# Transformer block: three mixed branches, attention, and a gated feed-forward layer

A Trainium2 kernel in Tile, and a series of changes to it. Each change is traced through the code, then its result is given.

In the large projections each fp32 operand is split into a rounded `hi` part and a remainder `lo`, and matmuls on both parts accumulate in PSUM. Three branches are gated and mixed, then projected through `wt_o`; a loop over `NFT` feature tiles fills `gh` and `gl`, and two `Pair` objects compute the down projection. There, `quad` multiplies two feature tiles with seven products instead of eight, from weight sums that `weight_sums` stored earlier in the DRAM tile `made` (`Y` steps) or that are formed on the spot (`Q` steps). The strings `FIRST` and `SECOND` give the order of the steps, and all `K` steps but the last two place weights for the end in slots of the tags `gh` and `gl`. Data dependencies and slot releases are tracked automatically, while `fixed` and `in_line` additionally queue each operation behind the previous one on its engine.

## The inputs

The reference program's inputs, by name, type and shape:

~~~text
x: float32 [1, 256, 2048]
norm_mix_pre: float32 [1, 2048]
norm_mix_post: float32 [1, 2048]
norm_ffn_pre: float32 [1, 2048]
norm_ffn_post: float32 [1, 2048]
w_in: float32 [1, 2048, 12848]
conv_a_w: float32 [1, 31, 1024]
conv_a_b: float32 [1, 1024]
ln_a_g: float32 [1, 1024]
ln_a_b: float32 [1, 1024]
w_a_out: float32 [1, 1024, 2048]
ln_b_g: float32 [1, 1024]
ln_b_b: float32 [1, 1024]
sg_w: float32 [1, 8, 128, 128]
sg_b: float32 [1, 8, 128]
w_b_out: float32 [1, 1024, 2048]
cmp_pe_k: float32 [1, 32, 64]
cmp_w1_k: float32 [1, 32, 64, 256]
cmp_w2_k: float32 [1, 256, 64]
cmp_pe_v: float32 [1, 32, 64]
cmp_w1_v: float32 [1, 32, 64, 256]
cmp_w2_v: float32 [1, 256, 64]
w_c_out: float32 [1, 1024, 2048]
w_o: float32 [1, 2048, 2048]
w_up: float32 [1, 2048, 11264]
ffn_conv_w: float32 [1, 3, 11264]
ffn_conv_b: float32 [1, 11264]
w_down: float32 [1, 5632, 2048]
~~~

## The kernel

This version passes the check below. Parts that the changes do not touch are left out, as marked.

~~~python
from collections import deque
from contextlib import ExitStack
import concourse.bass as bass
import concourse.tile as tile
from concourse import mybir
from concourse._compat import with_exitstack
F32 = mybir.dt.float32
R = mybir.dt.float32r
AF = mybir.ActivationFunctionType
ALU = mybir.AluOpType
AX = mybir.AxisListType
PSUM = bass.MemoryType.PSUM
D = 2048
T = 256
KT = 16
FF = 5632
NFT = FF // 128
EPS = 1e-6
EARLY = [(0, 1), (2, 3), (4, 5), (6, 7), (8, 9), (11, 12), (13, 14), (15, 16), (17, 18), (19, 20)]
LATE = [(22, 23), (24, 25)]
PLAIN = [*range(26, 33), 10, 21, *range(33, NFT)]
PAIRS = EARLY + LATE
FIRST = "PPYPPPYLYPPYLYPPPPYPYYPPPYYPYPYPPP"
SECOND = "PPPRRRRYWPWYPYWPYWGYPYPYPYKPPKYPPYPPPBYYKK"
MADE = [(p, j) for p, steps in enumerate((FIRST, SECOND)) for j, c in enumerate(c for c in steps if c in "QY") if c == "Y"]
BA, BB, BC, BG = 2100, 2200, 2200, 2500
PR = 1000
WARM = [512] * 12 + [128] * 2
S1, S2, S3 = 6, 12, 14
TINY = 1e-30
NEG = -1e30
C_NMP, C_NFP, C_CW, C_CB, C_LG, C_LB, C_PK, C_PV, C_FW, C_FB = 0, 16, 32, 280, 288, 296, 304, 320, 336, 600
N_FP = 688
K_MK, K_CA, K_C1, K_BM, K_KM, K_RJ, K_ID, K_END = 0, 256, 288, 320, 448, 512, 516, 644
@with_exitstack
def block(ctx: ExitStack, tc: tile.TileContext, x, xf, fp, cst, rows, sgw, w1, w2, wf_a, wt_bv, wf_bu, wf_c,
          wt_vs, wf_q, wt_g, wt_p, wt_o, wf_up, wt_dn, wt_dq, out):
    nc = tc.nc
    V, S, PE, G = nc.vector, nc.scalar, nc.tensor, nc.gpsimd
    PZ = ctx.enter_context(tc.tile_pool(name="pz", bufs=1))
    P0 = ctx.enter_context(tc.tile_pool(name="p0", bufs=1))
    PH_ctx = ExitStack()
    PH = PH_ctx.enter_context(tc.tile_pool(name="ph", bufs=1, side="right"))
    PS = ctx.enter_context(tc.tile_pool(name="ps", bufs=4, space=PSUM))
    marks = set()
    PB = {}
    def banks(single, double):
        if PB:
            PB["ctx"].close()
        PB["ctx"] = ctx.enter_context(ExitStack())
        PB["pool"] = PB["ctx"].enter_context(tc.tile_pool(name=f"pb{single}{len(marks)}", bufs=single, space=PSUM))
        PB["double"] = double
    def bank(shape, name):
        return PB["pool"].tile(shape, F32, tag="bg", name=name)
    def two_banks(shape, name):
        return PB["pool"].tile(shape, F32, tag="bg2", bufs=PB["double"], name=name)
    def row(i0, n):
        return bass.AP(tensor=rows.tensor, offset=rows.offset + i0, ap=[[0, 128], [1, n]])
    bg = deque()
    debt = [0.0]
    def pump(ns):
        debt[0] = min(debt[0], 0.0) + ns if not bg else debt[0] + ns
        while bg and debt[0] > 0:
            try:
                debt[0] -= next(bg[0])
            except StopIteration:
                bg.popleft()
    uid = [0]
    behind = []
    def fetch(src, n):
        uid[0] += 1
        raw = P0.tile([128, 1024], F32, tag="wraw", bufs=5, name=f"wraw{uid[0]}")
        fetched[0] = nc.sync.dma_start(raw[:, :n], src).ins
        return raw
    fetched = [None]
    def rests(name):
        return P0.tile([128, 1152], R, tag="wlo", bufs=4, name=name)
    def spread(k):
        return k % 8 * 128 + (0, 16, 20)[(k > 0) + (k == KT - 1)]
    def split2(raw):
        hi = P0.tile([128, 1024], R, tag="whi", bufs=4, name="s" + raw.name)
        lo = rests("r" + raw.name)[:, 0:1024]
        for c in (slice(0, 512), slice(512, 1024)):
            with chained():
                a = S.activation(hi[:, c], raw[:, c], AF.Copy)
                v = V.tensor_sub(lo[:, c], raw[:, c], hi[:, c].bitcast(F32))
            chain[:] = [a.ins, v.ins]
        return hi, lo
    chain = []
    def chained():
        order = ExitStack()
        for ins in chain:
            order.enter_context(tc.issue_after(ins))
        return order
    def piece(src, n, into=None, first=None):
# ... lines 96 to 99 left out
        else:
            hi = P0.tile([128, 1024], R, tag="whi", bufs=4, name=f"whi{uid[0]}")
# ... lines 102 to 114 left out
    def apart(lo, raw, hi, first, do=None):
        for a, b, to in ((0, 128, 0), (128, 1024, 144)) if first else ((0, 896, 16), (896, 1024, 916)):
            x = (lo[:, to:to + b - a], raw[:, a:b], hi[:, a:b].bitcast(F32))
            if do:
                do(V, V.tensor_sub, *x)
            else:
                V.tensor_sub(*x)
    def granule(src, feat=False):
        return [piece(src[:, a:a + 1024], 1024, first=not a if feat else None) for a in (0, 1024)]
    def ftile(src, mov):
        hs = granule(src, True)
        ps = PS.tile([128, 2, T], F32, tag="acc", name=f"ps{uid[0]}")
        mm_f(ps, hs, mov)
        return ps
    def mm_f(ps, ws, mov):
        for run in lumps(ps, ws, mov):
            run()
    def lumps(ps, ws, mov, t=None):
        ts = slice(0, T) if t is None else slice(t * 128, t * 128 + 128)
        n = 8 * len(ws)
        m = 8 if n > 8 else 7
        def h(ks):
            for k in ks:
                c = (k % 8) * 128
                ins = PE.matmul(ps[:, :, ts], lhsT=ws[k // 8][0][:, c:c + 128], rhs=mov[:, k, :, ts],
                                start=(k == 0 and not t), stop=(k == n - 1), skip_group_check=t is not None).ins
            return ins
        def l(ks):
            for k in ks:
                c = spread(k)
                ins = PE.matmul(ps[:, 1, ts], lhsT=ws[k // 8][1][:, c:c + 128], rhs=mov[:, k, 0, ts], start=False,
                                stop=False, skip_group_check=True).ins
            return ins
        return [lambda: h(range(m)), lambda: l(range(n)), lambda: h(range(m, n))]
    pe_last = [None]
    def in_line(work, *args):
        with tc.issue_after(pe_last[0]):
            pe_last[0] = work(*args)
    def mm_t(ps, xh, xl, hi, lo, first, last):
        PE.matmul(ps, lhsT=xh, rhs=hi, start=first, stop=False)
        PE.matmul(ps, lhsT=xh, rhs=lo, start=False, stop=False)
        return PE.matmul(ps, lhsT=xl, rhs=hi, start=False, stop=last).ins
    def until(name):
        while name not in marks:
            try:
                debt[0] -= next(bg[0])
            except StopIteration:
                bg.popleft()
    def mark(name):
        marks.add(name)
        yield 0
    T1 = {}
    def fsum(ps, dst, scale=1.0, rb=None):
        t1 = T1["pool"].tile([128, T], F32, tag="q", bufs=T1["bufs"], name=f"t1_{uid[0]}")
        with tc.high_priority(offset=int(PR)):
            S.activation(t1, ps[:, 1], AF.Copy)
            V.tensor_add(t1 if rb is not None else dst, ps[:, 0], t1)
            if rb is not None:
                V.scalar_tensor_tensor(dst, t1, scale, rb, op0=ALU.mult, op1=ALU.mult)
    act_last = [None]
    def rsqrt(pool, var, n, nm):
        if n == T:
            y, t = q1("rsy" + nm), q1("rst" + nm)
        else:
            y = pool.tile([128, n], F32, tag=f"rs_y{n}", bufs=2, name="rsy" + nm)
            t = pool.tile([128, n], F32, tag=f"rs_t{n}", bufs=2, name="rst" + nm)
        act_last[0] = S.activation(y, var, AF.Sqrt).ins
        V.reciprocal(y, y)
        V.tensor_mul(t, y, y)
        V.scalar_tensor_tensor(t, t, -0.5, var, op0=ALU.mult, op1=ALU.mult)
        V.scalar_tensor_tensor(y, t, 1.5, y, op0=ALU.add, op1=ALU.mult)
        return y
    fps = PZ.tile([128, N_FP], F32, name="fps")
    idn = PH.tile([128, 128], F32, name="idn")
    P1c = ExitStack()
    P1 = P1c.enter_context(tc.tile_pool(name="p1", bufs=1))
    T1["pool"], T1["bufs"] = P1, 12
    def q1(name, shape=(128, T)):
        return P1.tile(list(shape), F32, tag="q", bufs=12, name=name)
    def s16(pool, shape, dt, name):
        return pool.tile(shape, dt, tag="s16", bufs=1 if pool is P0 else 3, name=name)
    def s8(shape, dt, name):
        return P1.tile(shape, dt, tag="s8", bufs=4, name=name)
    xt = s16(P1, [128, KT, T], F32, "xt")
    raws = []
    def xin(a, b, queue=nc.sync):
        with ExitStack() as after:
            if a >= 4:
                after.enter_context(tc.issue_after(fetched[0]))
            fetched[0] = queue.dma_start(xt[:, a:b], xf[:, a:b]).ins
    xin(0, 1, S)
    S.dma_start(fps[:, 0:C_CW], fp[:, 0:C_CW])
    xin(1, 2, S)
    raws.append(fetch(wt_bv[0, :, 0:512], 512))
# ... lines 209 to 214 left out
    warm = PZ.tile([128, 1], F32, name="warm")
# ... lines 216 to 219 left out
    wz = P1.tile([128, 512], mybir.dt.bfloat16, tag="q", bufs=12, name="wz")
    G.memset(wz, 1.0)
    wp0 = PS.tile([128, 512], F32, tag="acc", name="warm0")
    for n in WARM:
        PE.matmul(wp0[:, 0:n], lhsT=wz[:, 0:128], rhs=wz[:, 0:n], start=True, stop=True)
    cs = P1.tile([128, K_END - 128], F32, name="cs")
    ones = P1.tile([128, 128], F32, name="ones")
    G.memset(ones, 1.0 / 1024)
    def diag(r, nm):
        dg = q1(f"dg{nm}", (128, 128)) if nm[0] == "h" else small(f"dg{nm}", (128, 128))
        return dg, V.tensor_scalar(dg, ident, r, None, op0=ALU.mult).ins
    def norm1(parts, nm, n=1):
        v = PZ.tile([128, n], F32, tag=f"ssv{n}", bufs=4, name="ssv" + nm)
        V.reduce_sum(v, parts, axis=AX.X)
        variance[0] = V.tensor_scalar(v, v, 1.0 / D, EPS, op0=ALU.mult, op1=ALU.add).ins
        return rsqrt(PZ, v, n, nm)
    variance = [None]
    junk = P0.tile([128, 512], mybir.dt.bfloat16, name="junk")
    hT = PH.tile([128, KT, 2, T], R, tag="hT", name="hT")
    PH.tile([128, 120], F32, name="fill")
    def enter(k):
        w = fps[:, C_NMP + k:C_NMP + k + 1]
        with chained():
            a = S.activation(hT[:, k, 0], xt[:, k], AF.Copy, scale=w)
            v = V.scalar_tensor_tensor(hT[:, k, 1], xt[:, k], w, hT[:, k, 0].bitcast(F32), op0=ALU.mult,
                                       op1=ALU.subtract)
        chain[:] = [a.ins, v.ins]
    sq = s8([128, 4, T], F32, "sq")
    def square(k):
        i = k % 3 + 1 if k else 0
        with chained():
            a = S.activation(sq[:, i], xt[:, k], AF.Square)
            if k:
                v = V.tensor_add(sq[:, 0], sq[:, 0], sq[:, i])
                chain[:] = [a.ins, v.ins]
# ... lines 255 to 257 left out
    rh = P1.tile([128, 2], F32, name="rh")
# ... lines 259 to 263 left out
    def tables(i):
        if i == 0:
            nc.sync.dma_start(fps[:, C_CW:], fp[:, C_CW:])
            G.tensor_scalar(fps[:, C_CW:C_CB], fps[:, C_CW:C_CB], 0.5, None, op0=ALU.mult)
        elif i == 1:
            nc.sync.dma_start(cs, cst[:, 0:K_END - 128])
        elif i == 2:
            nc.sync.dma_start(rgb.rearrange("p a n -> p (a n)"), row(4096, 2048))
        elif i == 4:
            nc.sync.dma_start(rsg[:, 0], sgw)
            for g in range(8):
                G.affine_select(rsg[:, 0, g], rsg[:, 0, g], pattern=[[1, 128]], compare_op=ALU.is_ge, fill=0.0,
                                base=0, channel_multiplier=-1)
        elif i == 5:
            nc.sync.dma_start(rsg[:, 1].rearrange("p g t -> p (g t)"), row(6144, 1024))
    def rms_sum():
        ssp = bank([128, 2], "ssp")
        for t in range(2):
            in_line(lambda: PE.matmul(ssp[:, t:t + 1], lhsT=sq[:, 0, t * 128:t * 128 + 128], rhs=ones[:, 0:1],
                                      start=True, stop=True).ins)
        with tc.high_priority(offset=int(PR)):
            v = PZ.tile([128, 2], F32, tag="ssv2", bufs=4, name="ssvx")
            V.tensor_scalar(v, ssp, 1024.0 / D, EPS, op0=ALU.mult, op1=ALU.add)
            r0 = rsqrt(PZ, v, 2, "x")
            V.tensor_scalar(rh, r0, 0.5, None, op0=ALU.mult)
            return r0, [diag(r0[:, t:t + 1], f"h{t}")[0] for t in range(2)]
    def rms_all(dgs):
        rbp = bank([128, T], "rbp")
        for t in range(2):
            in_line(lambda: PE.matmul(rbp[:, t * 128:t * 128 + 128], lhsT=ones, rhs=dgs[t], start=True, stop=True).ins)
        with tc.high_priority(offset=int(PR)):
            S.activation(rb, rbp, AF.Copy, scale=1024.0)
# ... lines 296 to 299 left out
    pv = {(cb, t): PS.tile([128, 512], F32, tag="acc", name=f"pv{cb}_{t}") for cb in range(2) for t in range(2)}
# ... lines 301 to 340 left out
    def gelus(cb):
        for t in range(2):
            with tc.high_priority(offset=int(PR)):
                S.activation(vb[:, t, cb * 512:cb * 512 + 512], pv[cb, t], AF.Gelu, scale=r0[:, t:t + 1])
# ... lines 345 to 352 left out
    def lnb_gen():
        mv = P1.tile([128, 2, 2], F32, name="mv")
        st = P1.tile([128, 2, 2, 6], F32, name="bst")
# ... lines 356 to 360 left out
        var = P1.tile([128, 2], F32, name="bvar")
# ... lines 362 to 378 left out
    def conv_gen(i):
        js = (2 * i, 2 * i + 1)
        def w(j, k):
            return fps[:, C_CW + j * 31 + k:C_CW + j * 31 + k + 1]
        for j in js:
            S.activation(ca[:, j], hb[:, j, 30:286], AF.Identity, bias=fps[:, C_CB + j:C_CB + j + 1],
                         scale=w(j, 30))
        for k in range(30):
            for j in js:
                V.scalar_tensor_tensor(ca[:, j], hb[:, j, k:k + T], w(j, k), ca[:, j], op0=ALU.mult,
                                       op1=ALU.add)
                yield 400
    def lna_gen():
        def total(acc, nm):
            ps = bank([128, T], "lnp" + nm)
            PE.matmul(ps, lhsT=ones, rhs=acc, start=True, stop=True)
            return ps
# ... lines 396 to 431 left out
    BUDGET = BA
# ... lines 433 to 447 left out
    BUDGET = BB
    ub = s8([128, 8, T], F32, "ub")
    Bt_box = {}
    def sg_gen(gi):
        ps = bank([128, 2, 128], f"psg{gi}")
        for t in range(2):
# ... lines 454 to 475 left out
    BUDGET = BC
# ... lines 477 to 481 left out
    kcb = P1.tile([128, 2, 32], F32, name="kcb")
    vbd = P1.tile([128, 2, 4, 128], F32, name="vbd")
# ... lines 484 to 506 left out
    def cmp_gen(kv):
# ... lines 508 to 528 left out
        hid = P1.tile([128, 2, 64], F32, tag="hid", bufs=2, name=f"hid{kv}")
        for h in range(2):
            th = P1.tile([128, 64], F32, tag="hth", bufs=2, name=f"hth{kv}{h}")
# ... lines 532 to 556 left out
    sel = P1.tile([128, 64], F32, name="sel")
# ... lines 558 to 569 left out
    gsg = P1.tile([128, 2, 48], F32, name="gsg")
    pvs = [[PS.tile([128, 304 if b == 0 else 256], F32, tag="acc", name=f"pvs{t}{b}") for b in range(2)]
# ... lines 572 to 595 left out
    def cmp_attn(qt):
# ... lines 597 to 603 left out
        m = P1.tile([128, 16], F32, tag="cm", name=f"cm{qt}")
        def bc(a):
            return a[:, None, :].to_broadcast([128, 16, 16])
        def bi(a):
            return a[:, :, None].to_broadcast([128, 16, 16])
        V.tensor_add(e, psf, bc(cs[:, K_CA + qt * 16:K_CA + qt * 16 + 16]))
# ... lines 610 to 629 left out
    def in_turns(work):
        last = None
        for out, lhsT, rhs, start, stop in work:
            with ExitStack() as order:
                if last is not None:
                    order.enter_context(tc.issue_after(last))
                last = PE.matmul(out, lhsT=lhsT, rhs=rhs, start=start, stop=stop, skip_group_check=True).ins
    half = [slice(0, 64), slice(64, 128)]
    class Unit:
        def __init__(self, qt, gg, br):
            self.at = qt, gg, br
            self.nm = f"{qt}{gg}{br}"
        def scores(self):
# ... lines 643 to 649 left out
            m = self.m = P1.tile([128, 2, 8], F32, tag="am", bufs=2, name="am" + self.nm)
# ... lines 651 to 707 left out
    def attn():
        units = [Unit(qt, gg, br) for qt in range(2) for gg in range(2) for br in range(2)]
        yield from units[0].scores()
        for n, u in enumerate(units):
            if n + 1 < len(units):
                yield from units[n + 1].scores()
            yield from u.weights()
            if u.at[2] == 0:
                O = bank([128, 4, 128], "O" + u.nm)
            yield from u.values(O)
    for qt in range(2):
        bg.append(cmp_attn(qt))
    def alloc_C():
        Ct_box["t"] = s16(P1, [128, 8, 2, T], R, "Ct")
        Ct_box["ep"] = s16(P1, [128, 2, 2, 4, T], F32, "ep")
        banks(2, 1)
        yield 0
    def single():
        banks(4, 0)
        yield 0
    bg.append(alloc_C())
    bg.append(attn())
    bg.append(single())
    bg.append(mark("C"))
    BUDGET = BG
    mac = s16(P0, [128, 2, D], F32, "mac")
    mix = {}
    made = tc.dram_tile([max(len(MADE), 1), 128, 2560], F32, name="made")
    def weight_sums():
        for n, (p, j) in enumerate(MADE):
            y = P1.tile([128, 2560], F32, tag="wsum", name=f"wsum{n}")
            L, U = slice(0, 512), slice(512, 1024)
            b, a, t = y[:, 0:1024], y[:, 1024:2048], y[:, 2048:2560]
            if n == 0:
                for x in (b, a):
                    G.tensor_copy(x[:, 0:1], now[0][:, 0:1].bitcast(F32))
            G.dma_start(b, wt_dq[p, j][:, 0:1024])
            G.dma_start(a, wt_dq[p, j][:, 1024:])
            yield
            G.tensor_sub(t, b[:, L], a[:, U])
            G.dma_start(made[n, :, 1024:1536], t)
            G.tensor_sub(a[:, U], a[:, U], a[:, L])
            G.dma_start(made[n, :, 0:1024], a)
            yield
            G.tensor_sub(b[:, L], b[:, L], a[:, U])
            G.tensor_sub(b[:, U], b[:, U], b[:, L])
            G.dma_start(made[n, :, 1536:], b)
            yield
    making, now = weight_sums(), [None]
    def branch(bi, act_of):
        for cb in range(4):
            pg = [PS.tile([128, 512], F32, tag="acc", name=f"pg{bi}{cb}{t}") for t in range(2)]
            for q in range(4):
                hs = granule(wt_g[(bi * 4 + cb) * 4 + q])
                for k in range(4 * q, 4 * q + 4):
                    hi, lo = hs[(k % 4) // 2]
                    c = slice((k % 2) * 512, (k % 2) * 512 + 512)
                    for t in range(2):
                        ts = slice(t * 128, t * 128 + 128)
                        mm_t(pg[t], hT[:, k, 0, ts], hT[:, k, 1, ts], hi[:, c], lo[:, c], k == 0, k == KT - 1)
                now[0] = hs[1][1]
                if bi >= 0:
                    next(making, None)
                if q < 3:
                    pump(BUDGET)
            tgs = {}
            for t in range(2):
                for a in range(2):
                    tgs[t, a] = q1(f"mg{bi}{cb}{t}{a}")
                    with tc.high_priority(offset=int(PR)):
                        S.activation(tgs[t, a], pg[t][:, a * 256:a * 256 + 256], AF.Tanh, scale=rh[:, t:t + 1])
            marks.add("gates")
            pump(BUDGET)
            py = [PS.tile([128, 512], F32, tag="acc", name=f"py{bi}{cb}{t}") for t in range(2)]
            for q in range(2):
                hs = granule(wt_p[(bi * 4 + cb) * 2 + q])
                if cb == 0 and q == 0:
                    until("BAC"[bi])
                    if bi == 2:
                        mix["h"] = s16(P1, [128, KT, T], R, "mh")
                        mix["l"] = s16(P1, [128, KT, T], R, "ml")
                act = act_of()
                for k in range(4 * q, 4 * q + 4):
                    hi, lo = hs[(k % 4) // 2]
                    c = slice((k % 2) * 512, (k % 2) * 512 + 512)
                    for t in range(2):
                        ts = slice(t * 128, t * 128 + 128)
                        mm_t(py[t], act[:, k, 0, ts], act[:, k, 1, ts], hi[:, c], lo[:, c], k == 0, k == 7)
                now[0] = hs[1][1]
                if bi >= 0:
                    next(making, None)
                if q == 0:
                    pump(BUDGET)
            for t in range(2):
                for a in range(2):
                    cc = slice(cb * 512 + a * 256, cb * 512 + a * 256 + 256)
                    y = mac[:, t, cc] if bi == 0 else tgs[t, a]
                    with tc.high_priority(offset=int(PR)):
                        V.scalar_tensor_tensor(y, tgs[t, a], 1.0, py[t][:, a * 256:a * 256 + 256], op0=ALU.add,
                                               op1=ALU.mult)
                        if bi:
                            V.tensor_add(mac[:, t, cc], mac[:, t, cc], y)
            if bi == 2:
                bg.append(mix_gen(cb))
            pump(BUDGET)
    def mix_gen(cb):
        for k in range(4 * cb, 4 * cb + 4):
            pt = bank([128, T], f"pm{k}")
            for t in range(2):
                PE.transpose(pt[:, t * 128:t * 128 + 128], mac[:, t, k * 128:k * 128 + 128], ident)
            S.activation(mix["h"][:, k], pt, AF.Copy, scale=0.5)
            V.scalar_tensor_tensor(mix["l"][:, k], pt, 0.5, mix["h"][:, k].bitcast(F32), op0=ALU.mult,
                                   op1=ALU.subtract)
            yield 500
    branch(0, lambda: Bt_box["t"])
    branch(1, lambda: At)
    until("A")
    branch(2, lambda: Ct_box["t"])
    for _ in making:
        pass
    mh, ml = mix["h"], mix["l"]
# ... lines 829 to 834 left out
    ss1 = [PZ.tile([128, 4], F32, tag="ss4", bufs=3, name=f"ss1{t}") for t in range(2)]
    ss2 = PZ.tile([128, 2, 8], F32, tag="ss8", name="ss2")[:, :, 0:4]
    po = {}
    def wo(cb, p):
        return wt_o[cb * 4 + p // 2][:, (p % 2) * 1024:(p % 2) * 1024 + 1024]
    def mm_o(cb, t, p, hl, halves=(0, 1)):
        if p == 0 and 0 in halves:
            po[cb, t] = PS.tile([128, 512], F32, tag="acc", name=f"po{cb}_{t}")
        ts = slice(t * 128, t * 128 + 128)
        for i in halves:
            k = 2 * p + i
            last = mm_t(po[cb, t], mh[:, k, ts], ml[:, k, ts], hl[0][:, i * 512:i * 512 + 512],
                        hl[1][:, i * 512:i * 512 + 512], k == 0, k == KT - 1)
        return last
    def done_o(cb, t):
        cc = slice(cb * 512, cb * 512 + 512)
        S.activation(junk, po[cb, t], AF.Square, accum_out=ss1[t][:, cb:cb + 1])
        if cb < 3:
            V.tensor_mul(y1[:, t, cc], po[cb, t], rw[:, cc])
# ... lines 854 to 862 left out
    def fixed(eng, op, *args, **kw):
        with ExitStack() as order:
            order.enter_context(tc.high_priority())
            for ins in seq.get(eng, ()):
                order.enter_context(tc.issue_after(ins))
            seq[eng] = [op(*args, **kw).ins]
    def order_of(last):
        seq[V] = seq[S] = list(last)
# ... lines 871 to 883 left out
    HELD = [(2, 5), (2, 6), (2, 7)] + [(3, p) for p in range(8)]
# ... lines 885 to 895 left out
    h2k = PH.tile([128, 4, 2, 1024], R, tag="hT", name="h2k")
# ... lines 897 to 906 left out
    for n, (cb, p) in enumerate(HELD):
        for i in range(2):
# ... lines 909 to 912 left out
            if (n, i) == (3, 1):
                h2 = PH.tile([128, KT, 2, T], R, tag="hT", name="h2T")
# ... lines 915 to 929 left out
    pu2 = [PS.tile([128, 2, T], F32, tag="acc", name=f"pu{f}") for f in range(2)]
    def up_hi(f, ks, t):
        ts = slice(t * 128, t * 128 + 128)
        for k in ks:
            ins = PE.matmul(pu2[f][:, :, ts], lhsT=ws2[f][k // 8][0][:, k % 8 * 128:k % 8 * 128 + 128],
                            rhs=h2[:, k, :, ts], start=(k == 0 and t == 0), stop=(k == KT - 1 and t == 1),
                            skip_group_check=True).ins
        return ins
    def up_lo(f, ks):
        for k in ks:
            ins = PE.matmul(pu2[f][:, 1], lhsT=ws2[f][k // 8][1][:, spread(k):spread(k) + 128],
                            rhs=h2[:, k, 0], start=False, stop=False, skip_group_check=True).ins
        return ins
    def residual(c):
        cc = slice(c * 512, c * 512 + 512)
        fixed(V, V.scalar_tensor_tensor, y1[:, 1, cc], y1[:, 1, cc], r1, x2[:, 1, cc], op0=ALU.mult, op1=ALU.add)
    v1 = PZ.tile([128, 1], F32, tag="ssv1", bufs=4, name="ssvo1")
    r1 = PZ.tile([128, 1], F32, tag="rs_y1", bufs=2, name="rsyo1")
    t1 = PZ.tile([128, 1], F32, tag="rs_t1", bufs=2, name="rsto1")
# ... lines 949 to 951 left out
    hi, lo = P0.tile([128, 1024], R, tag="whi", bufs=4, name="whilast"), rests("wlolast")
# ... lines 953 to 958 left out
    quarter = [range(4 * c, 4 * c + 4) for c in range(4)]
    in_line(up_hi, 0, range(KT), 0)
    in_line(up_hi, 1, range(12), 0)
    for c in range(4):
# ... lines 963 to 967 left out
        if c == 0:
            residual(2)
            fixed(V, V.tensor_mul, y1[:, 1, 1536:], po[3, 1], rw[:, 1536:])
            in_line(up_hi, 1, range(12, KT), 0)
        elif c == 1:
            residual(3)
            apart(lo, raw, hi, False, fixed)
# ... lines 975 to 979 left out
    for f in range(2):
        in_line(up_hi, f, quarter[3], 1)
    P1c.close()
    P2 = ctx.enter_context(tc.tile_pool(name="p2", bufs=1))
    P2b_ctx = ExitStack()
    sums_of = [P2.tile([128, 2, 5, 3, 128], R, name="se")]
    gh = [P2.tile([128, 11, T], R, tag="gh", bufs=4, name=f"gh{i}") for i in range(4)]
    gl = [P2.tile([128, 11, T], R, tag="gl", bufs=4, name=f"gl{i}") for i in range(4)]
    P2b = P2b_ctx.enter_context(tc.tile_pool(name="p2b", bufs=1))
    T1["pool"], T1["bufs"] = P2b, 2
    def small(name, shape=(128, T), dt=F32):
        return P2b.tile(list(shape), dt, tag="fa", bufs=5, name=name)
    rb2 = junk.bitcast(F32)
    ones2 = small("ones2", (128, 128))
    G.memset(ones2, 1.0)
    raw = [fetch(wf_up[2][:, a:a + 1024], 1024) for a in (0, 1024)]
    hs = []
    for i in range(2):
        hi, lo = P0.tile([128, 1024], R, tag="whi", bufs=4, name=f"whif2{i}"), rests(f"wlof2{i}")
        fixed(S, S.activation, hi, raw[i], AF.Copy)
        apart(lo, raw[i], hi, not i, fixed)
        hs.append((hi, lo))
    with ExitStack() as order:
        order.enter_context(tc.high_priority())
        for ins in seq[V] + seq[S]:
            order.enter_context(tc.issue_after(ins))
        junk3 = small("junk3", (128, 512), mybir.dt.bfloat16)
        for t in range(2):
            for c in range(4):
# ... lines 1009 to 1012 left out
                else:
                    S.activation(junk, xc, AF.Square, accum_out=ss2[:, t, c:c + 1])
        r2 = norm1(ss2, "f", 2)
    kept_y = tc.dram_tile([128, 2, D], F32, name="kept_y")
    for t in range(2):
        G.dma_start(kept_y[:, t], y1[:, t])
    sums_of.append(s16(P0, [128, 2, 5, 3, 128], R, "se2"))
    def sums_at(j):
        return sums_of[j // 5][:, 0, j % 5], sums_of[j // 5][:, 1, j % 5]
    pu2.append(PS.tile([128, 2, T], F32, tag="acc", name="pu2"))
    for run in lumps(pu2[2], hs, h2):
        in_line(run)
    rbp2 = bank([128, T], "rbp2")
    with tc.issue_after(pe_last[0]):
        for t in range(2):
            PE.matmul(rbp2[:, t * 128:t * 128 + 128], lhsT=ones2, rhs=diag(r2[:, t:t + 1], f"f{t}")[0], start=True,
# ... lines 1029 to 1031 left out
    def g2(k, ts):
        return gh[k // 11][:, k % 11, ts], gl[k // 11][:, k % 11, ts]
    def loose(eng, op, *args, **kw):
        return op(*args, **kw)
    def sums(st, a0, a1, k0, dst, do=loose):
        h, l = g2(k0, H2)
        do(V, V.tensor_add, st[:, 1], a0[:, H2], a1[:, H2])
        do(V, V.tensor_sub, st[:, 2], st[:, 1], a0[:, H1])
        do(V, V.tensor_sub, st[:, 3], a1[:, H1], st[:, 2])
        do(S, S.activation, dst[0], st[:, 1:4], AF.Copy)
        do(V, V.tensor_sub, st[:, 0], a0[:, H1], a0[:, H2])
        do(S, S.activation, h, st[:, 0], AF.Copy)
        do(V, V.tensor_sub, dst[1], st[:, 1:4], dst[0].bitcast(F32))
        do(V, V.tensor_sub, l, st[:, 0], h.bitcast(F32))
    for i in range(NFT):
        acc = []
        for v in range(2):
            f = 2 * i + v
            with tc.issue_after(pe_last[0]):
                pu = pu2[f] if f < 3 else ftile(wf_up[f], h2)
            s = P2b.tile([128, T], F32, tag="fs", bufs=2, name=f"fs{f}")
            fsum(pu, s, rb=rb2)
            a = small(f"fa{f}")
            w = [fps[:, C_FW + f * 3 + k:C_FW + f * 3 + k + 1] for k in range(3)]
            S.activation(a, s, AF.Identity, bias=fps[:, C_FB + f:C_FB + f + 1], scale=w[2])
            V.scalar_tensor_tensor(a[:, 1:T], s[:, 0:T - 1], w[1], a[:, 1:T], op0=ALU.mult, op1=ALU.add)
            V.scalar_tensor_tensor(a[:, 2:T], s[:, 0:T - 2], w[0], a[:, 2:T], op0=ALU.mult, op1=ALU.add)
            acc.append(a)
        S.activation(acc[0], acc[0], AF.Silu)
        V.tensor_mul(acc[0], acc[0], acc[1])
        ts = H1 if i in [k for k, _ in EARLY] else slice(0, T)
        h, l = g2(i, ts)
        S.activation(h, acc[0][:, ts], AF.Copy)
        V.tensor_sub(l, acc[0][:, ts], h.bitcast(F32))
        for j, (k0, k1) in enumerate(EARLY):
            if i == k0:
                first = acc[0]
            elif i == k1:
                st = P2b.tile([128, 4, 128], F32, tag="st", name=f"st{j}")
                sums(st, first, acc[0], k0, sums_at(j))
    P2b_ctx.close()
    PH_ctx.close()
    P2c = ctx.enter_context(tc.tile_pool(name="p2c", bufs=1))
    P2d = ctx.enter_context(tc.tile_pool(name="p2d", bufs=1, side="right"))
    res = P2d.tile([128, 2, D], F32, name="res")
    gain = P2d.tile([128, 1024], F32, name="gain")
    sums_of.append(P2c.tile([128, 2, len(LATE), 3, 128], R, name="sl"))
    ss3 = PZ.tile([128, 2, 8], F32, tag="ss8", name="ss3")
    G.memset(ss3, 0.0)
    nc.sync.dma_start(gain, row(2048, 1024))
    order_of(())
    def high(hi, x):
        fixed(S, S.activation, hi, x, AF.Copy)
    def rest(lo, x, hi):
        fixed(V, V.tensor_sub, lo, x, hi.bitcast(F32))
    def cycle(makers):
        n = [0]
        def take(name, *args):
            n[0] += 1
            return makers[(n[0] - 1) % len(makers)](name, *args)
        return take
    def spare(x):
        return lambda name, dt=R: P2d.tile([128, 1024], dt, tag=f"y{x}", name=name)
    def extra(x):
        return lambda name, dt=R: P2c.tile([128, 1024], dt, tag=f"x{x}", name=name)
    def tagged(tag, bufs, dtype):
        return [lambda name, dt=dtype: P0.tile([128, 1024], dt, tag=tag, bufs=bufs, name=name)] * bufs
    raws_of = cycle(tagged("wraw", 5, F32) + [spare(1)])
    whi = cycle(tagged("whi", 4, R) + [spare(0)])
    wlo = cycle([lambda name, dt=R: rests(name)[:, 0:1024]] * 4)
    scratch = raws_of
    count = [0]
    def load(src, n=1024):
        count[0] += 1
        to = raws_of(f"u{count[0]}", F32)
        nc.sync.dma_start(to[:, :n], src)
        return to
    def split(x, into=None):
        hi, lo = into or (whi(f"h{count[0]}"), wlo(f"l{count[0]}"))
        high(hi, x)
        rest(lo, x, hi)
        return hi, lo
    def weights(src, into=None):
        return split(load(src), into)
    def fourth(tag):
        return P2c.tile([128, 512], R, tag=tag, name=f"{tag}_{count[0]}")
    class Pair:
        def __init__(self, p):
            self.p = p
            main = [PS.tile([128, 512], F32, tag="acc", name=f"pd{p}a{i}") for i in range(4)]
            side = [bank([128, 512], f"pd{p}b{i}") for i in range(4)]
            if not p:
                main, side = side, main
            self.c = [main[0:2], main[2:4]]
            self.p1, self.p5, self.p6, self.p7 = side
            self.begun, self.left = set(), {}
        def mm(self, bank, a, w, last=False):
            first = id(bank) not in self.begun
            self.begun.add(id(bank))
            for j, (x, y) in enumerate(((0, 0), (0, 1), (1, 0))):
                ins = PE.matmul(bank, lhsT=a[x], rhs=w[y], start=first and j == 0, stop=last and j == 2).ins
            return ins
        def plain(self, i):
            hi, lo = weights(wt_dn[self.p, i])
            for n in range(2):
                c = slice(n * 512, n * 512 + 512)
                for t in range(2):
                    in_line(self.mm, self.c[t][n], g2(PLAIN[i], (H1, H2)[t]), (hi[:, c], lo[:, c]),
                            self.p == 0 and i == len(PLAIN) - 1)
        def quad(self, j):
            if (self.p, j) in MADE:
                m = made[MADE.index((self.p, j))]
                b, a, t = (weights(x) for x in (wt_dq[self.p, j][:, 0:1024], m[:, 0:1024], m[:, 1024:2048]))
                return self.seven(j, b, a, t, split(load(m[:, 2048:], 512)[:, 0:512], (fourth("h4"), fourth("l4"))))
            b, a = (load(wt_dq[self.p, j][:, x:x + 1024]) for x in (0, 1024))
            L, U = slice(0, 512), slice(512, 1024)
            t = scratch(f"t{self.p}{j}", F32)
            (hb, lb), (ha, la), (ht, lt) = ((whi(f"h{x}{self.p}{j}"), wlo(f"l{x}{self.p}{j}")) for x in "bat")
            h4, l4 = fourth("h4"), fourth("l4")
            high(hb, b)
            fixed(V, V.tensor_sub, t[:, L], b[:, L], a[:, U])
            fixed(V, V.tensor_sub, a[:, U], a[:, U], a[:, L])
            high(ha, a)
            rest(lb, b, hb)
            fixed(V, V.tensor_sub, t[:, U], b[:, L], a[:, U])
            high(ht, t)
            rest(la, a, ha)
            fixed(V, V.tensor_sub, b[:, U], b[:, U], t[:, U])
            high(h4, b[:, U])
            rest(lt, t, ht)
            rest(l4, b[:, U], h4)
            self.seven(j, (hb, lb), (ha, la), (ht, lt), (h4, l4))
        def seven(self, j, b, a, t, f):
            k0, k1 = PAIRS[j]
            last = j == len(PAIRS) - 1
            L, U = slice(0, 512), slice(512, 1024)
            sh, sl = sums_at(j)
            s1, s2, s4 = ((sh[:, i], sl[:, i]) for i in range(3))
            for bank_, act, (h, l), c in (
                    (self.c[0][1], s4, b, L), (self.c[0][0], g2(k1, H1), b, U),
                    (self.p1, g2(k0, H1), a, L), (self.p5, s1, a, U),
                    (self.p7, g2(k0, H2), t, L), (self.p6, s2, t, U),
                    (self.c[1][0], g2(k1, H2), f, L)):
                side = any(bank_ is x for x in (self.p1, self.p5, self.p6, self.p7))
                in_line(self.mm, bank_, act, (h[:, c], l[:, c]), last and side)
        def at(self, t, n):
            x = (2 * self.p + n) * 512
            return res[:, t, x:x + 512]
        def combine(self):
            fixed(S, S.activation, self.at(0, 0), self.p1, AF.Copy)
            fixed(V, V.tensor_add, self.at(1, 0), self.p6, self.at(0, 0))
            fixed(V, V.tensor_add, self.at(0, 1), self.p5, self.at(1, 0))
            fixed(V, V.tensor_add, self.at(1, 1), self.p7, self.at(0, 1))
            fixed(V, V.tensor_add, self.at(1, 0), self.p7, self.at(1, 0))
        def result(self, t, n, do):
            r, col = self.at(t, n), 2 * self.p + n
            do(V, V.tensor_add, r, self.c[t][n], r)
            do(S, S.activation, junk, r, AF.Square, accum_out=ss3[:, t, col:col + 1])
        def result2(self, t, n):
            r, col, ps = self.at(t, n), 2 * self.p + n, self.c[t][n]
            a, b = slice(0, 256), slice(256, 512)
            V.tensor_add(r[:, a], ps[:, a], r[:, a])
            S.activation(junk[:, a], r[:, a], AF.Square, accum_out=ss3[:, t, col:col + 1])
            V.tensor_add(r[:, b], ps[:, b], r[:, b])
            V.scalar_tensor_tensor(junk[:, b], r[:, b], 1.0, r[:, b], op0=ALU.mult, op1=ALU.mult,
                                   accum_out=ss3[:, t, col + 1:col + 2])
        def weigh(self, t, n, do=loose):
            do(V, V.tensor_mul, self.at(t, n), self.at(t, n), gain[:, n * 512:n * 512 + 512])
    def late(j):
        k0, k1 = LATE[j]
        tmp = scratch(f"sums{j}", F32)
        a = tmp[:, 0:512].rearrange("p (k t) -> p k t", k=2)
        gi, gk = divmod(k0, 11)
        fixed(V, V.tensor_add, a, gh[gi][:, gk:gk + 2].bitcast(F32), gl[gi][:, gk:gk + 2].bitcast(F32))
        sums(tmp[:, 512:].rearrange("p (s t) -> p s t", s=4), a[:, 0], a[:, 1], k0, sums_at(len(EARLY) + j), fixed)
    def keep():
        n = len(kept)
        into = None
        if n < SECOND.count("K") - 2:
            kt = P2.tile([128, 11, T], R, tag=("gh", "gl")[n % 2], bufs=4, name=f"kept{n}")
            into = [kt[:, 4 * x:4 * x + 4].rearrange("p b c -> p (b c)") for x in range(2)]
        k = SECOND.count("P") + n
        kept.append((PLAIN[k], weights(wt_dn[1, k], into)))
    first, kept = Pair(0), []
    i = j = n = 0
    for c in FIRST:
        if c == "P":
            first.plain(i)
            i += 1
        elif c == "L":
            late(n)
            n += 1
        else:
            first.quad(j)
            j += 1
    first.combine()
    second = Pair(1)
    i = j = n = 0
    for c in SECOND:
        if c == "P":
            second.plain(i)
            i += 1
        elif c == "R":
            first.result(n // 2, n % 2, fixed)
            n += 1
        elif c == "W":
            first.weigh((n - 4) // 2, n % 2, fixed)
            n += 1
        elif c == "G":
            nc.sync.dma_start(gain, row(3072, 1024))
        elif c == "B":
            yb = s16(P0, [128, 2, D], F32, "yb")
            for t in range(2):
                G.dma_start(yb[:, t], kept_y[:, t])
        elif c == "K":
            keep()
        else:
# ... lines 1249 to 1251 left out
    P2d.tile([128, 120], F32, name="fill2")
    for t in range(2):
        for n in range(2):
            c = slice(n * 512, n * 512 + 512)
            for k, (hi, lo) in kept:
                in_line(second.mm, second.c[t][n], g2(k, (H1, H2)[t]), (hi[:, c], lo[:, c]), k == PLAIN[-1])
            if n:
                S.activation(warm, ss3[:, 0, 2:3], AF.Sqrt)
# ... lines 1260 to 1279 left out
    def feat(w, cols):
        k = w.shape[0] // 128
        w = w[:, cols].reshape(k, 128, -1, 128)
        return c(w.transpose(2, 1, 0, 3)).reshape(w.shape[2], 128, k * 128)
    def tok(w, cols):
        k = w.shape[0] // 512
        w = w[:, cols].reshape(k, 4, 128, -1, 512)
        return c(w.transpose(3, 0, 2, 1, 4)).reshape(w.shape[3] * k, 128, 2048)
    def pm(a, n):
        a = a.reshape(-1, n, 128)
        return a.transpose(2, 1, 0).reshape(128, -1)
# ... lines 1291 to 1306 left out
    def halves(a):
        a = a.reshape(16, 2, 64, *a.shape[2:])
        return c(a.swapaxes(0, 1).swapaxes(1, 2)).reshape(128, 16, *a.shape[3:])
# ... lines 1310 to 1314 left out
    def paired(a):
        return a[..., up_cols]
# ... lines 1317 to 1348 left out
def kernel(**inputs):
# ... lines 1350 to 1355 left out
    for name, a in lay.items():
        arrays[f"in_{name}_dram"] = a
        args.append(nc.dram_tensor(f"in_{name}_dram", a.shape, mybir.dt.from_np(a.dtype), kind="ExternalInput").ap())
    args.append(nc.dram_tensor("out_0_dram", (2, 128, D), F32, kind="ExternalOutput").ap())
# ... lines 1360 to 1364 left out
~~~

## The check

Each version is built for the chip and then run in the instruction-level simulator with its race detector on. The run must end, and the outputs must be finite and agree with the reference within bounds. A version can fail by a data race (a PSUM bank conflict among them), a semaphore race, a deadlock, NaN or inf, wrong values, a read of memory that it has not written, or a refusal by the build. The simulator fills memory that was never written with NaN and refuses most reads of bytes that still belong to an earlier tile. Tile gives a tile its slot at its first write; tiles of one tag take their slots in the order in which the code first writes them, while other ready work may be reordered; a deadlock over slots is found when the kernel is built.

## Change 1, to the kernel above

~~~diff
--- before.py
+++ after.py
@@ -733,27 +733,36 @@
     mac = s16(P0, [128, 2, D], F32, "mac")
     mix = {}
     made = tc.dram_tile([max(len(MADE), 1), 128, 2560], F32, name="made")
-    def weight_sums():
-        for n, (p, j) in enumerate(MADE):
-            y = P1.tile([128, 2560], F32, tag="wsum", name=f"wsum{n}")
+    def after(x):
+        y = now[0][:, 0:2].bitcast(F32)[:, 0:1] if now[0] is junk else now[0][:, 0:1].bitcast(F32)
+        V.tensor_copy(x[:, 0:1], y)
+    def weight_sums(quads, room):
+        for n in quads:
+            p, j = MADE[n]
+            y = room(n)
             L, U = slice(0, 512), slice(512, 1024)
             b, a, t = y[:, 0:1024], y[:, 1024:2048], y[:, 2048:2560]
-            if n == 0:
-                for x in (b, a):
-                    G.tensor_copy(x[:, 0:1], now[0][:, 0:1].bitcast(F32))
+            for x in (b, a):
+                after(x)
             G.dma_start(b, wt_dq[p, j][:, 0:1024])
             G.dma_start(a, wt_dq[p, j][:, 1024:])
             yield
-            G.tensor_sub(t, b[:, L], a[:, U])
+            yield
+            after(t)
+            V.tensor_sub(t, b[:, L], a[:, U])
             G.dma_start(made[n, :, 1024:1536], t)
-            G.tensor_sub(a[:, U], a[:, U], a[:, L])
+            yield
+            V.tensor_sub(a[:, U], a[:, U], a[:, L])
             G.dma_start(made[n, :, 0:1024], a)
             yield
-            G.tensor_sub(b[:, L], b[:, L], a[:, U])
-            G.tensor_sub(b[:, U], b[:, U], b[:, L])
+            V.tensor_sub(b[:, L], b[:, L], a[:, U])
+            yield
+            V.tensor_sub(b[:, U], b[:, U], b[:, L])
             G.dma_start(made[n, :, 1536:], b)
             yield
-    making, now = weight_sums(), [None]
+            yield
+    MIXER = min(len(MADE), 6)
+    making, now = weight_sums(range(MIXER), lambda n: P1.tile([128, 2560], F32, tag="wsum", name=f"wsum{n}")), [None]
     def branch(bi, act_of):
         for cb in range(4):
             pg = [PS.tile([128, 512], F32, tag="acc", name=f"pg{bi}{cb}{t}") for t in range(2)]
@@ -766,7 +775,7 @@
                         ts = slice(t * 128, t * 128 + 128)
                         mm_t(pg[t], hT[:, k, 0, ts], hT[:, k, 1, ts], hi[:, c], lo[:, c], k == 0, k == KT - 1)
                 now[0] = hs[1][1]
-                if bi >= 0:
+                if bi >= 1:
                     next(making, None)
                 if q < 3:
                     pump(BUDGET)
@@ -794,7 +803,7 @@
                         ts = slice(t * 128, t * 128 + 128)
                         mm_t(py[t], act[:, k, 0, ts], act[:, k, 1, ts], hi[:, c], lo[:, c], k == 0, k == 7)
                 now[0] = hs[1][1]
-                if bi >= 0:
+                if bi >= 1:
                     next(making, None)
                 if q == 0:
                     pump(BUDGET)
@@ -983,6 +992,7 @@
     P2 = ctx.enter_context(tc.tile_pool(name="p2", bufs=1))
     P2b_ctx = ExitStack()
     sums_of = [P2.tile([128, 2, 5, 3, 128], R, name="se")]
+    early = [P2.tile([128, 11 * T], F32, tag=tag, bufs=4, name="made" + tag) for tag in ("gh", "gl")]
     gh = [P2.tile([128, 11, T], R, tag="gh", bufs=4, name=f"gh{i}") for i in range(4)]
     gl = [P2.tile([128, 11, T], R, tag="gl", bufs=4, name=f"gl{i}") for i in range(4)]
     P2b = P2b_ctx.enter_context(tc.tile_pool(name="p2b", bufs=1))
@@ -1045,12 +1055,20 @@
         do(V, V.tensor_sub, l, st[:, 0], h.bitcast(F32))
     for i in range(NFT):
         acc = []
+        if i == 31:
+            for steps in making:
+                for _ in steps:
+                    pass
         for v in range(2):
             f = 2 * i + v
+            if (2 * i + v) % 3 == 0:
+                for steps in making:
+                    next(steps, None)
             with tc.issue_after(pe_last[0]):
                 pu = pu2[f] if f < 3 else ftile(wf_up[f], h2)
             s = P2b.tile([128, T], F32, tag="fs", bufs=2, name=f"fs{f}")
             fsum(pu, s, rb=rb2)
+            now[0] = s
             a = small(f"fa{f}")
             w = [fps[:, C_FW + f * 3 + k:C_FW + f * 3 + k + 1] for k in range(3)]
             S.activation(a, s, AF.Identity, bias=fps[:, C_FB + f:C_FB + f + 1], scale=w[2])
@@ -1099,7 +1117,7 @@
     raws_of = cycle(tagged("wraw", 5, F32) + [spare(1)])
     whi = cycle(tagged("whi", 4, R) + [spare(0)])
     wlo = cycle([lambda name, dt=R: rests(name)[:, 0:1024]] * 4)
-    scratch = raws_of
+    scratch = cycle([extra(0)])
     count = [0]
     def load(src, n=1024):
         count[0] += 1
~~~

The change moves the `weight_sums` arithmetic to the Vector engine in smaller steps, limits the first `making` generator to `MIXER` quads, adds `early` tiles and stepping of `making` inside the `NFT` loop, and gives `scratch` its own tile. Two things are to be checked: whether every entry of `made` that `Pair.quad` loads has been written, and whether the `early` tiles leave `gh` and `gl` their slots.

`MADE` holds 24 entries, since `FIRST` and `SECOND` have 12 `Y` steps each, and `MIXER` is `min(len(MADE), 6)`. The one call of `weight_sums` receives `range(MIXER)`, so it stores `made[0]` to `made[5]`. Branches 1 and 2 call `next` on it 48 times, and six entries of seven yields make 42, so it has ended before `for _ in making:`. The diff binds `making` to this generator only. In the `NFT` loop `for steps in making:` walks an exhausted generator and has no trips, neither at every third `f` nor at `i == 31`. Entries 6 to 23 are never stored. The seventh `Y` of `FIRST` is `first.quad(6)`, and `(0, 6)` is in `MADE`, so `weights` loads `m[:, 0:1024]` of entry 6: 128 × 1024 words that the simulator left as NaN.

Both `early` tiles stay unwritten, because `room` is only the `P1` lambda. A tile gets its slot at its first write, so `gh` and `gl` keep all four slots of each tag. The slots hold, but the load of entry 6 reads NaN.

Verdict: it produces NaN or inf.

Result: the version produced NaN or inf.

~~~text
NonfiniteError: made_3219 has 131072 nan elements, 100%
~~~

## Change 2, to the kernel above

~~~diff
--- before.py
+++ after.py
@@ -17,11 +17,11 @@
 NFT = FF // 128
 EPS = 1e-6
 EARLY = [(0, 1), (2, 3), (4, 5), (6, 7), (8, 9), (11, 12), (13, 14), (15, 16), (17, 18), (19, 20)]
-LATE = [(22, 23), (24, 25)]
-PLAIN = [*range(26, 33), 10, 21, *range(33, NFT)]
+LATE = [(22, 23), (24, 25), (26, 27)]
+PLAIN = [*range(28, 33), 10, 21, *range(33, NFT)]
 PAIRS = EARLY + LATE
-FIRST = "PPYPPPYLYPPYLYPPPPYPYYPPPYYPYPYPPP"
-SECOND = "PPPRRRRYWPWYPYWPYWGYPYPYPYKPPKYPPYPPPBYYKK"
+FIRST = "PPPYPLYPQPLYPQPYPLYPQPYPQPYPQPYPPP"
+SECOND = "PPPRRRRWYWPWYWPYGYPYPYPYPYKPYKYKYPKBPYYKK"
 MADE = [(p, j) for p, steps in enumerate((FIRST, SECOND)) for j, c in enumerate(c for c in steps if c in "QY") if c == "Y"]
 BA, BB, BC, BG = 2100, 2200, 2200, 2500
 PR = 1000
@@ -733,27 +733,32 @@
     mac = s16(P0, [128, 2, D], F32, "mac")
     mix = {}
     made = tc.dram_tile([max(len(MADE), 1), 128, 2560], F32, name="made")
-    def weight_sums():
-        for n, (p, j) in enumerate(MADE):
-            y = P1.tile([128, 2560], F32, tag="wsum", name=f"wsum{n}")
+    def weight_sums(quads, room):
+        for n in quads:
+            p, j = MADE[n]
+            y = room(n)
             L, U = slice(0, 512), slice(512, 1024)
             b, a, t = y[:, 0:1024], y[:, 1024:2048], y[:, 2048:2560]
-            if n == 0:
-                for x in (b, a):
-                    G.tensor_copy(x[:, 0:1], now[0][:, 0:1].bitcast(F32))
+            for x in (b, a):
+                V.tensor_copy(x[:, 0:1], now[0][:, 0:2].bitcast(F32)[:, 0:1] if now[0] is junk else now[0][:, 0:1].bitcast(F32))
             G.dma_start(b, wt_dq[p, j][:, 0:1024])
             G.dma_start(a, wt_dq[p, j][:, 1024:])
             yield
-            G.tensor_sub(t, b[:, L], a[:, U])
+            yield
+            V.tensor_sub(t, b[:, L], a[:, U])
             G.dma_start(made[n, :, 1024:1536], t)
-            G.tensor_sub(a[:, U], a[:, U], a[:, L])
+            yield
+            V.tensor_sub(a[:, U], a[:, U], a[:, L])
             G.dma_start(made[n, :, 0:1024], a)
             yield
-            G.tensor_sub(b[:, L], b[:, L], a[:, U])
-            G.tensor_sub(b[:, U], b[:, U], b[:, L])
+            V.tensor_sub(b[:, L], b[:, L], a[:, U])
+            yield
+            V.tensor_sub(b[:, U], b[:, U], b[:, L])
             G.dma_start(made[n, :, 1536:], b)
             yield
-    making, now = weight_sums(), [None]
+            yield
+    MIXER = min(len(MADE), 8)
+    making, now = weight_sums(range(MIXER), lambda n: P1.tile([128, 2560], F32, tag="wsum", name=f"wsum{n}")), [None]
     def branch(bi, act_of):
         for cb in range(4):
             pg = [PS.tile([128, 512], F32, tag="acc", name=f"pg{bi}{cb}{t}") for t in range(2)]
@@ -766,7 +771,8 @@
                         ts = slice(t * 128, t * 128 + 128)
                         mm_t(pg[t], hT[:, k, 0, ts], hT[:, k, 1, ts], hi[:, c], lo[:, c], k == 0, k == KT - 1)
                 now[0] = hs[1][1]
-                if bi >= 0:
+                if bi == 2:
+                    next(making, None)
                     next(making, None)
                 if q < 3:
                     pump(BUDGET)
@@ -794,7 +800,8 @@
                         ts = slice(t * 128, t * 128 + 128)
                         mm_t(py[t], act[:, k, 0, ts], act[:, k, 1, ts], hi[:, c], lo[:, c], k == 0, k == 7)
                 now[0] = hs[1][1]
-                if bi >= 0:
+                if bi == 2:
+                    next(making, None)
                     next(making, None)
                 if q == 0:
                     pump(BUDGET)
@@ -983,6 +990,7 @@
     P2 = ctx.enter_context(tc.tile_pool(name="p2", bufs=1))
     P2b_ctx = ExitStack()
     sums_of = [P2.tile([128, 2, 5, 3, 128], R, name="se")]
+    early = [P2.tile([128, 11 * T], F32, tag=tag, bufs=4, name="made" + tag) for tag in ("gh", "gl")]
     gh = [P2.tile([128, 11, T], R, tag="gh", bufs=4, name=f"gh{i}") for i in range(4)]
     gl = [P2.tile([128, 11, T], R, tag="gl", bufs=4, name=f"gl{i}") for i in range(4)]
     P2b = P2b_ctx.enter_context(tc.tile_pool(name="p2b", bufs=1))
@@ -990,6 +998,7 @@
     def small(name, shape=(128, T), dt=F32):
         return P2b.tile(list(shape), dt, tag="fa", bufs=5, name=name)
     rb2 = junk.bitcast(F32)
+    now[0] = junk
     ones2 = small("ones2", (128, 128))
     G.memset(ones2, 1.0)
     raw = [fetch(wf_up[2][:, a:a + 1024], 1024) for a in (0, 1024)]
@@ -1019,6 +1028,7 @@
     sums_of.append(s16(P0, [128, 2, 5, 3, 128], R, "se2"))
     def sums_at(j):
         return sums_of[j // 5][:, 0, j % 5], sums_of[j // 5][:, 1, j % 5]
+    making = [weight_sums(range(MIXER + x, len(MADE), 2), lambda n: early[(n - MIXER) % 2]) for x in range(2)]
     pu2.append(PS.tile([128, 2, T], F32, tag="acc", name="pu2"))
     for run in lumps(pu2[2], hs, h2):
         in_line(run)
@@ -1045,12 +1055,20 @@
         do(V, V.tensor_sub, l, st[:, 0], h.bitcast(F32))
     for i in range(NFT):
         acc = []
+        if i == 31:
+            for steps in making:
+                for _ in steps:
+                    pass
         for v in range(2):
             f = 2 * i + v
+            if (2 * i + v) % 3 == 0:
+                for steps in making:
+                    next(steps, None)
             with tc.issue_after(pe_last[0]):
                 pu = pu2[f] if f < 3 else ftile(wf_up[f], h2)
             s = P2b.tile([128, T], F32, tag="fs", bufs=2, name=f"fs{f}")
             fsum(pu, s, rb=rb2)
+            now[0] = s
             a = small(f"fa{f}")
             w = [fps[:, C_FW + f * 3 + k:C_FW + f * 3 + k + 1] for k in range(3)]
             S.activation(a, s, AF.Identity, bias=fps[:, C_FB + f:C_FB + f + 1], scale=w[2])
@@ -1096,10 +1114,10 @@
         return lambda name, dt=R: P2c.tile([128, 1024], dt, tag=f"x{x}", name=name)
     def tagged(tag, bufs, dtype):
         return [lambda name, dt=dtype: P0.tile([128, 1024], dt, tag=tag, bufs=bufs, name=name)] * bufs
-    raws_of = cycle(tagged("wraw", 5, F32) + [spare(1)])
-    whi = cycle(tagged("whi", 4, R) + [spare(0)])
+    raws_of = cycle(tagged("wraw", 5, F32) + [spare(0)])
+    whi = cycle(tagged("whi", 4, R))
     wlo = cycle([lambda name, dt=R: rests(name)[:, 0:1024]] * 4)
-    scratch = raws_of
+    scratch = cycle([extra(0)])
     count = [0]
     def load(src, n=1024):
         count[0] += 1
~~~

The change adds a third `LATE` pair, reorders `FIRST` and `SECOND`, and splits `weight_sums` between branch 2 and the `NFT` loop, where it works in `early` tiles. Two things are to be checked: whether the `early` tiles are finished before `gh[3]` and `gl[3]` need their slots, and whether each `kept` tile's slot is free of later reads by `second.quad` and `second.plain`.

`MADE` has 8 + 13 = 21 entries and `MIXER` is 8, so entries 8 to 20 go to the two later generators: seven through `early[0]`, six through `early[1]`. Both write first at `f` = 0. Tag `gh` is then first written by `early[0]`, by `gh[0]` at `i` = 0, `gh[1]` at 11, `gh[2]` at 22 and `gh[3]` at 33: five tiles for four slots. At `i == 31` both generators run to their end, so every access to the `early` tiles stands before `i` = 33. Outside their own tiles they read only `junk`, `s` and weights, so `gh[3]` and `gl[3]` wait on earlier work alone.

`SECOND.count("K") - 2` is 4: `kept0` and `kept2` use `gh`, `kept1` and `kept3` use `gl`. `gh[0]` and `gl[0]` are last read by `second.quad(4)` and `second.plain(5)`; eight `Y` and nine `P` precede the first `K`. `gh[1]` and `gl[1]` are last read by `second.quad(9)` and `second.plain(6)`. The third `K` follows the tenth `Y`, and the fourth comes later. Each slot is released by matmuls ahead of the tile that takes it.

Verdict: it passes the check.

Result: the version passed the check.

## Change 3, on top of change 2

~~~diff
--- before.py
+++ after.py
@@ -1068,7 +1068,6 @@
                 pu = pu2[f] if f < 3 else ftile(wf_up[f], h2)
             s = P2b.tile([128, T], F32, tag="fs", bufs=2, name=f"fs{f}")
             fsum(pu, s, rb=rb2)
-            now[0] = s
             a = small(f"fa{f}")
             w = [fps[:, C_FW + f * 3 + k:C_FW + f * 3 + k + 1] for k in range(3)]
             S.activation(a, s, AF.Identity, bias=fps[:, C_FB + f:C_FB + f + 1], scale=w[2])
@@ -1114,10 +1113,10 @@
         return lambda name, dt=R: P2c.tile([128, 1024], dt, tag=f"x{x}", name=name)
     def tagged(tag, bufs, dtype):
         return [lambda name, dt=dtype: P0.tile([128, 1024], dt, tag=tag, bufs=bufs, name=name)] * bufs
-    raws_of = cycle(tagged("wraw", 5, F32) + [spare(0)])
-    whi = cycle(tagged("whi", 4, R))
+    raws_of = cycle(tagged("wraw", 5, F32) + [spare(1)])
+    whi = cycle(tagged("whi", 4, R) + [spare(0)])
     wlo = cycle([lambda name, dt=R: rests(name)[:, 0:1024]] * 4)
-    scratch = cycle([extra(0)])
+    scratch = raws_of
     count = [0]
     def load(src, n=1024):
         count[0] += 1
~~~

The change stops pointing `now[0]` at `s` in the `NFT` loop, adds a spare tile to `whi`, and lets `scratch` draw from `raws_of` again. Two things are to be checked: whether `junk` holds written, live bytes at each copy `weight_sums` makes from it, and whether the `raws_of` tiles shared by `load` and `scratch` get their slots without waiting on work ordered behind them.

`now[0] = junk` stands before the `NFT` loop, and the loop no longer rebinds it. `junk` is a single tile of `P0`, a pool that stays open, and `S.activation(junk, po[cb, t], AF.Square, ...)` writes all 512 columns during the output projection. Each copy reads two bf16 columns as one fp32 word, and the DMA that follows overwrites the copied word, so the value reaches no sum. Both generators end at `i == 31`, and the next writer of `junk`, in `result`, comes after the loop and waits for these reads. The bytes are written and live.

`raws_of` cycles over five `wraw` slots and `y1`. A `Q` step draws three tiles, `b`, `a` and `t`; a `Y` step draws four, each split before the next; `P`, `K` and `L` draw one. Every reader of a drawn tile is a `fixed` Scalar or Vector operation of the same step. A draw that comes round to a used slot therefore waits for operations that stand earlier in both chains, and the first write of `t` is itself behind them on the Vector chain. No wait points forward.

Verdict: it passes the check.

Result: the version passed the check.
